# A change to a kernel

A Trainium2 kernel in raw Bass. Each change is traced through the code before it is run; then its result is given, and at the end why.

## The inputs

From the reference program:

~~~python
D_MODEL = 1024
BATCH = 1
SEQ = 512
DEPTH = 2
HEAD_DIM = 64
EPS = 1e-6
NEG_INF = -1e30
A_HEADS = 8
A_BRANCHES = ((128, 1), (512, 4), (2048, 16))
T5_BUCKETS = 32
T5_MAX_DIST = 1024
B_HEADS = 8
B_Q_RANK = 768
B_KV_RANK = 256
B_NOPE = 64
B_ROPE = 32
B_V = 64
ROPE_BASE = 10000.0
ATTN_BLOCK = 128
C_GROUPS = 8
C_GROUP_W = 64
C_CHUNK = 128
C_WIDTH = C_GROUPS * C_GROUP_W
D_HEADS = 8
GRID_W = 64
NA_ROWS = 8
NA_COLS = 16
FFN_HIDDEN = -(-8 * D_MODEL // (3 * 256)) * 256
A_WIDTH = A_HEADS * HEAD_DIM
D_WIDTH = D_HEADS * HEAD_DIM
EVEN_IN = 3 * A_WIDTH + B_Q_RANK + B_KV_RANK + B_ROPE
EVEN_MIX = A_WIDTH + B_HEADS * B_V
ODD_IN = 2 * C_WIDTH + 3 * D_WIDTH
ODD_MIX = C_WIDTH + D_WIDTH
N_EVEN = (DEPTH + 1) // 2
N_ODD = DEPTH // 2
DEPTH_2 = 1
HEAD_SIZE = 64
D_RWKV = D_MODEL
N_HEADS_RWKV = D_RWKV // HEAD_SIZE
DECAY_RANK = 64
AAA_RANK = 64
GATE_RANK = 128
VRES_RANK = 32
D_CONV = D_MODEL
CONV_WIDTH = 31
D_FF = 4 * D_MODEL
RMS_EPS = 1e-6
LN_EPS = 1e-5
DEPTH_3 = 1
def setup_inputs(seed=0):
    out = dict(first_inputs(seed))
    for name, value in second_inputs(seed + 1).items():
        if name != "x":
            out[name + "_2"] = value
    for name, value in third_inputs(seed + 2).items():
        if name != "x":
            out[name + "_3"] = value
    return out
def setup_inputs(seed=0):
    import zlib
    import numpy as np
    out = dict(_drawn_inputs(seed))
    spreads = {}
    factors = {'w_decay_up_2': 5.265,
     'k_k_2': 2.712,
     'gn_gain_2': 4.637,
     'gn_bias_2': 8.0,
     'conv_b_2': 8.0,
     'conv_ln_gain_2': 4.426,
     'conv_ln_bias_2': 8.0,
     'rel_bias_3': 6.65,
     'norm_mix_g_3': 3.576,
     'm_conv_w_3': 3.237,
     'm_conv_b_3': 200.0,
     'm_norm_g_3': 27.861,
     'da_lambda_3': 8.0,
     'da_norm_g_3': 25.915,
     'norm_ffn_g_3': 4.461,
     'ffn_conv_b_3': 4.79,
     'norm_ple_g_3': 200.0,
     'w_ple_gate_3': 28.744,
     'norm_final_g_3': 24.369,
     'p_3': 8.0,
     'w_ple_3': 8.0}
    for name, (base, spread) in spreads.items():
        noise = np.random.default_rng([zlib.crc32(name.encode()), seed]).standard_normal(out[name].shape)
        drawn = base * np.exp(spread * noise) if base else spread * noise
        out[name] = __import__('jax').numpy.asarray(drawn.astype(out[name].dtype))
    for name, factor in factors.items():
        out[name] = (out[name] * factor).astype(out[name].dtype)
    return out
~~~

## The kernel

This version passes the check below. Parts that the changes do not touch are left out, as marked.

~~~python
import math
from contextlib import ExitStack
import numpy as np
import concourse.bass as bass
from concourse import mybir
F32 = mybir.dt.float32
F32R = mybir.dt.float32r
ACT = mybir.ActivationFunctionType
ALU = mybir.AluOpType
AX = mybir.AxisListType.X
P = 128
S = 512
ST = S // P
D = 1024
DT = D // P
HD = 64
# ... lines 17 to 30 left out
        self.sem = ctx.enter_context(nc.semaphore(name))
# ... lines 32 to 85 left out
SQ = dict(ident=0, ones=1, flip=2, headones=3)
NTOP = 4
MASK = dict(upper=0, upper_incl=1, lev0=2, lev1=3, lev2=4, lev3=5, lev4=6, lev5=7, lev0t=8, eye=9)
NMASK = 10
VECS = [("norm_mix0", 8), ("norm_mix1", 8), ("norm_ffn0", 8), ("norm_ffn1", 8), ("q_gain", 6), ("kv_gain", 2),
        ("final1", 8), ("b_s", 8), ("norm_mix_2", 8), ("norm_ffn_2", 8), ("ada_b", 48), ("mu", 26), ("w0", 8), ("a0", 8),
# ... lines 92 to 98 left out
def build(nc, a, out, scratch, stop=None):
    top = ExitStack()
    with top:
        counts = []
        def sem(name, step=1, credit=0):
# ... lines 104 to 137 left out
        turned = sem("turned")
# ... lines 139 to 145 left out
        mixed = sem("mixed", credit=8)
# ... lines 147 to 159 left out
        mq = {n: sem("mq_" + n, 16 if n == "table" else 1) for n in ("table", "sq", "sum", "lo", "stat", "root", "ready", "kpe")}
        gated = sem("gated")
        mp = {n: sem("mp_" + n, 16 if n in ("stored", "rows", "last_rows", "band") else 1) for n in
              ("hi", "lo", "made", "took", "pre", "log", "e4", "stored", "conv", "rows", "last_rows", "band", "bcol_t")}
        en = {n: sem("en_" + n) for n in ("turned", "p_t", "ple", "rounded", "cut", "stat", "root", "scaled", "sg", "sig", "xdone", "sq", "sum", "y", "col", "rcol",
                                          "out_act", "out_dve")}
        mx = {n: sem("mx_" + n, 16 if n in ("spilled", "back") else 1) for n in ("both", "stat", "root", "shaped", "hi", "lo", "rounded", "cut", "act", "dve", "glu", "prod", "own", "zsum", "mean",
# ... lines 167 to 170 left out
        mg = dict(words=mq["table"], root=mq["root"], wt=en["turned"], wt_took=mp["took"], sub=mx["centered"], vn=en["scaled"], mixed=mixed,
                  gated=gated, turned=turned)
# ... lines 173 to 195 left out
        bank = [top.enter_context(nc.psum_tensor(f"bank{i}", [P, S], F32)) for i in range(8)]
        def vec(name, k=0, n=1):
            return vecs[:, VOFF[name] + k:VOFF[name] + k + n] if isinstance(k, int) else vecs[:, bass.ds(k + VOFF[name], n)]
        plan = []
        def projection(n, load, dmas=1):
            plan.append(dict(n=n, load=load, dmas=dmas, at=len(plan), s0=0, split=True, fresh=False, words=SLAB))
# ... lines 202 to 235 left out
        def tail_on_act(act, n, gain, both=None):
# ... lines 237 to 249 left out
        def tail_on_pool(pool, both=None):
# ... lines 251 to 273 left out
        def project(g, lo, hi=None, src=None, cut_here=(), scalar=None, vector=None, kts=None, group=1, tiles=None, mode="ch", cols=None,
# ... lines 275 to 316 left out
            def pe_slab(pe, j, i=None):
# ... lines 318 to 334 left out
                if shape and i is None and j == 0:
                    for k in range(nk):
                        pe.wait_ge(cut_acts.sem, cut_acts.done(k))
                        for m in range(4):
                            wc = slice(m * P, (m + 1) * P)
# ... lines 340 to 345 left out
                for m, size in enumerate(sizes):
# ... lines 347 to 352 left out
                    for k in order:
# ... lines 354 to 356 left out
                        if mode_of(j) == "ch":
                            to, wc, ac = ps[0:size, :], slice(off, off + size), slice(0, None)
                        else:
                            to, wc, ac = ps[:, 0:width], slice(0, width), slice(m * P, (m + 1) * P)
# ... lines 361 to 408 left out
            def cut_slab(dve, j, i=None):
                k0, nk = kts(j)
                words = nk * width_of(j)
                whole, high, low = (buf[:, slot_of(j), 0:words] for buf in (ring, ring_hi, ring_cut))
                here(dve, j, i)
                if slab_pre:
                    slab_pre(dve, j, ring[:, slot_of(j), 0:words])
# ... lines 416 to 418 left out
            def cut_ahead(dve):
                slot, words = nxt["s0"], nxt["words"]
                used = len([j for j in range(n) if slot_of(j) == slot])
                whole, high, low = (buf[:, slot, 0:words] for buf in (ring, ring_hi, ring_cut))
# ... lines 423 to 426 left out
            def slab_halves():
                words = kts(0)[1] * width_of(0)
                return slice(0, words // 2), slice(words // 2, words)
# ... lines 430 to 617 left out
        def tiled_operands(ctx, q_pair, k_pair, scale, home=None):
# ... lines 619 to 633 left out
            return dict(parts=(q_hi, k_hi, q_lo, k_lo), act=part_on_act, dve=part_on_dve, n=2)
        def wide_operands(parts, q_pair, k_pair, scale):
# ... lines 636 to 648 left out
            return dict(parts=(q_hi, k_hi, q_lo, k_lo), act=part_on_act, dve=part_on_dve, n=2)
        def pair_attention(ops, v_of, out_of, probs, probs_t, factor, biased=None, band=None, staged_first=False, beneath=None, each_pair=None,
# ... lines 651 to 654 left out
            with ExitStack() as ctx:
# ... lines 656 to 659 left out
                heads = [slice(0, 64), slice(64, 128)]
                with nc.Block() as block:
                    @block.tensor
                    def _(pe):
                        def score(s):
# ... lines 665 to 667 left out
                            own = slice(b * P, (b + 1) * P)
# ... lines 669 to 689 left out
                        def mix(s):
# ... lines 691 to 701 left out
                            last.then_inc(mixed.sem, 1)
# ... lines 703 to 722 left out
                    def _(dve):
# ... lines 724 to 738 left out
                        def copy(s):
                            dve.wait_ge(pturned.sem, pturned.done(2 * s + 1))
                            dve.wait_ge(mixed.sem, mixed.freed(s, 2))
# ... lines 742 to 749 left out
                        def finish(i):
                            dve.wait_ge(mixed.sem, mixed.done(B * i + B - 1))
# ... lines 752 to 781 left out
                    def _(act):
# ... lines 783 to 791 left out
                        def copy(s):
                            act.wait_ge(pturned.sem, pturned.done(2 * s))
                            act.wait_ge(mixed.sem, mixed.freed(s, 2))
# ... lines 795 to 830 left out
                for c in (copied_act, copied_dve, mixed):
# ... lines 832 to 835 left out
        def causal_attention(pairs, v_of, vdim, store, band, ops, at, beneath, last_band, act_extra, dve_extra):
            U, AHEAD = 8, 2
            with ExitStack() as ctx:
                probs, probs_t, biased = at
                q_hi, k_hi, q_lo, k_lo = ops["parts"]
                heads = [slice(0, 64), slice(64, 128)]
# ... lines 842 to 854 left out
                with nc.Block() as block:
                    @block.tensor
                    def _(pe):
                        def score(i, b):
                            if b == 0:
                                pe.wait_ge(staged.sem, staged.done(i))
                            own = slice(b * P, (b + 1) * P)
# ... lines 862 to 873 left out
                        def mix(i, u):
# ... lines 875 to 879 left out
                            last.then_inc(mixed.sem, 1)
# ... lines 881 to 893 left out
                    def _(dve):
# ... lines 895 to 903 left out
                        def finish(i, u):
                            dve.wait_ge(mixed.sem, mixed.done(i * U + u))
# ... lines 906 to 924 left out
                    def _(act):
# ... lines 926 to 931 left out
                        def copy(i, u):
                            act.wait_ge(pturned.sem, pturned.done(i * U + u))
                            act.wait_ge(mixed.sem, mixed.freed(i * U + u, 2))
# ... lines 935 to 954 left out
                for c in (scored, maxed, exped, pturned, pcopied, mixed, outdone):
# ... lines 956 to 971 left out
        def split_k(w, chunks, cols=1024):
            starts = [sum(chunks[:c]) for c in range(len(chunks))]
            g = listed([plain(w, chunks[c], c0, 512, starts[c]) for c0 in range(0, cols, 512) for c in range(len(chunks))])
            g["words"] = chunks[0] * 512
# ... lines 976 to 1036 left out
        with ExitStack() as ctx:
# ... lines 1038 to 1042 left out
            gain0 = lambda k: vec("norm_mix0", k)
            halves = [slice(0, SLAB // 2), slice(SLAB // 2, SLAB)]
            with nc.Block() as block:
                @block.sync
                def _(sp):
                    half_x = [slice(0, D // 2), slice(D // 2, D)]
# ... lines 1049 to 1068 left out
                def _(pe):
                    pe.wait_ge(loaded.sem, loaded.done(1))
                    for k in range(DT):
# ... lines 1072 to 1075 left out
                        last.then_inc(turned.sem, 1)
                    pe.wait_ge(padded.sem, padded.done(5))
                    for n, (c0, heads) in enumerate(((0, 8), (0, 8), (8, 4), (8, 4))):
                        pe.wait_ge(dve_took.sem, dve_took.done(n))
                        nc.tensor.matmul(bank[n][0:heads, :], table[:, c0:c0 + heads], onehot[:, n // 2, n % 2 * S:n % 2 * S + S],
                                         start=True, stop=True).then_inc(turned.sem, 1)
                @block.vector
                def _(dve):
                    dve.wait_ge(vecs_here.sem, vecs_here.done(0))
                    for k in range(DT):
                        dve.wait_ge(turned.sem, turned.done(k))
# ... lines 1087 to 1091 left out
                    for n, heads in enumerate((8, 8, 4, 4)):
                        dve.wait_ge(turned.sem, turned.done(DT + n))
                        cols = slice(n % 2 * S, n % 2 * S + S)
# ... lines 1095 to 1126 left out
            turned.advance(DT + 4)
            dve_took.advance(DT)
            dve_half.advance(4)
        def cut_beneath(g, tiles, after=None):
            slot = g["s0"]
            halves = [slice(0, SLAB // 2), slice(SLAB // 2, SLAB)]
# ... lines 1133 to 1160 left out
        def ending(gain):
# ... lines 1162 to 1165 left out
            def until(eng, name, n):
                eng.wait_ge(en[name].sem, en[name].done(n))
# ... lines 1168 to 1173 left out
            words = ring[:, s0, :]
            p_tok = words[:, 0:ST * 256].rearrange("p (t c) -> p t c", t=ST)
            w_ple = words[:, ST * 256:ST * 256 + 2 * D].rearrange("p (k c) -> p k c", k=2)
            P_TILES, PLE, GATE, OUT = range(0, 2), range(2, 10), range(10, 18), range(18, 26)
            tile_of = lambda q: bank[q % BANKS]
            with ExitStack() as ctx:
                p_t, ple, sg, otok = sb(ctx, "p_t", [P, 2, S]), sb(ctx, "ple", [P, DT, S]), sb(ctx, "sg3", [P, DT, S]), sb(ctx, "otok", [P, ST, D])
                sq_last = work[:, 0, :]
                with nc.Block() as block:
                    @block.sync
                    def _(sp):
                        sp.wait_ge(tile_done.sem, tile_done.done(DT - 1))
                        issue(sp, g_end, 2, (0, slot_of(2)))
                        for n in range(2 * ST):
                            until(sp, *out_done(n))
                            t, c = n % ST, slice(n // ST * S, n // ST * S + S)
# ... lines 1190 to 1192 left out
                    def _(pe):
# ... lines 1194 to 1197 left out
                        for k in P_TILES:
                            for t in range(ST):
                                last = nc.tensor.transpose(tile_of(k)[:, t * P:(t + 1) * P], p_tok[:, t, k * P:(k + 1) * P], ident)
                            last.then_inc(en["turned"].sem, 1)
# ... lines 1202 to 1242 left out
                    def _(act):
# ... lines 1244 to 1249 left out
                        act.activation(r_row, bank[6][:], ACT.Sqrt, bias=eps[:, 0:1], scale=1.0 / D).then_inc(en["root"].sem, 1)
# ... lines 1251 to 1277 left out
                    def _(dve):
# ... lines 1279 to 1287 left out
                        for k in P_TILES:
                            until(dve, "turned", k)
                            dve.tensor_copy(p_t[:, k, :], tile_of(k)[:]).then_inc(en["p_t"].sem, 1)
                        cut_slab(1)
                        until(dve, "root", 0)
# ... lines 1293 to 1317 left out
        def heads_to_channels(t, ss, factor, take, first=None, then=None, pe_first=None):
            with nc.Block() as block:
# ... lines 1320 to 1332 left out
                def _(dve):
# ... lines 1334 to 1346 left out
                    for k in range(4):
                        dve.wait_ge(turned.sem, turned.done(k))
# ... lines 1349 to 1352 left out
                def _(pe):
                    if pe_first:
                        pe_first(pe)
                    for k in range(4):
# ... lines 1357 to 1360 left out
                        last.then_inc(turned.sem, 1)
# ... lines 1362 to 1367 left out
            turned.advance(4)
# ... lines 1369 to 1371 left out
        def mlstm(conv, rows, tri, bcol, cum, mv, o_tok, loads, ss, dump):
            MHD = 128
            with ExitStack() as ctx:
# ... lines 1375 to 1389 left out
                with nc.Block() as block:
                    @block.tensor
                    def _(pe):
# ... lines 1393 to 1401 left out
                        def mix(i, u):
# ... lines 1403 to 1407 left out
                            last.then_inc(mixed.sem, 1)
# ... lines 1409 to 1422 left out
                    def _(dve):
# ... lines 1424 to 1445 left out
                        def finish(i, u):
                            c = slice(u, u + 1)
                            dve.wait_ge(mixed.sem, mixed.done(i * ST + u))
                            dve.tensor_scalar(o_tok[:, u, bass.ds(i * MHD, MHD)], o_ps[u % 2][:, 0:MHD], absden[:, c], None, ALU.mult).then_inc(outdone.sem, 1)
                        def head(i, last):
                            for u in range(ST):
# ... lines 1452 to 1455 left out
                                if u % 2 == 0:
                                    two_factors(slice(u, u + 2))
# ... lines 1458 to 1468 left out
                    def _(act):
# ... lines 1470 to 1475 left out
                        def copy(i, u):
                            act.wait_ge(pturned.sem, pturned.done(i * ST + u))
                            act.wait_ge(mixed.sem, mixed.freed(i * ST + u, 2))
                            act.activation(probs_t[:, u % 2, 0:keys(u)], pt_ps[u % 2][:, 0:keys(u)], ACT.Copy).then_inc(pcopied.sem, 1)
                        def square(n):
                            i, u = n // ST, n % ST
                            act.wait_ge(outdone.sem, outdone.done(n))
                            square_sum(act, o_tok[:, u, i * MHD:(i + 1) * MHD], ss[:, u * 4 + i:u * 4 + i + 1], dump)
# ... lines 1484 to 1508 left out
                for c in (scored, maxed, exped, weighed, pturned, pcopied, mixed, outdone, pool_did):
# ... lines 1510 to 1516 left out
        def rwkv(rkv, a_t, ld, gate):
            TURNS, LEV, G = S // LCH, 5, range(2)
            per = dict(kk=1, k2=1, rks=1, keysq=1, keysum=1, ss=1, rn=1, made=1, spread=1, bonsum=1, bon=1, ba=2, ba_took=2, ab=1,
                       ab_sb=1, yinit=1, ka=2, mk_took=2, tr=3, tr_sb=3, c=LEV, p=2 * LEV, p_sb=2 * LEV, yy=2 * LEV, y=2 * LEV, w=2, w_sb=2, u=2, u_sb=2,
                       h=2, h_sb=2, y_out=1, yc=1, ysq=1, var=1, rstd=1, yn=1, turn=1, out=1, fin=1)
            def until(eng, name, t, n=None):
                if t >= 0:
                    eng.wait_ge(rk[name].sem, rk[name].done(t * per[name] + (per[name] - 1 if n is None else n)))
            with ExitStack() as ctx:
# ... lines 1526 to 1547 left out
                heads = [slice(0, 64), slice(64, 128)]
                halves = [slice(0, SLAB // 2), slice(SLAB // 2, SLAB)]
                PP, UU, VV, Y, N = bank[0:2], bank[2:4], bank[4:6], bank[6], bank[7]
                def tok(t):
                    return slice(t * LCH, (t + 1) * LCH)
# ... lines 1553 to 1576 left out
                def per_head(name):
                    return vec(name, 0, DT).unsqueeze(2).broadcast_to([P, DT, LCH])
# ... lines 1579 to 1583 left out
                with nc.Block() as block:
                    @block.tensor
                    def _(pe):
# ... lines 1587 to 1613 left out
                        def turned(to, src):
# ... lines 1615 to 1626 left out
                        for T in range(TURNS + 1):
# ... lines 1628 to 1647 left out
                            if new:
# ... lines 1649 to 1651 left out
                                turned(PP[1], a_of(T)).then_inc(rk["tr"].sem, 1)
# ... lines 1653 to 1656 left out
                            if new:
                                until(pe, "ab_sb", T)
                                turned(PP[0], l_of(T)).then_inc(rk["tr"].sem, 1)
# ... lines 1660 to 1663 left out
                            if new:
                                until(pe, "tr_sb", T, 0)
                                turned(PP[1], v_of(T)).then_inc(rk["tr"].sem, 1)
                            for l in range(LEV if new else 0):
# ... lines 1668 to 1680 left out
                                if l == 4 and t >= 0:
                                    until(pe, "yn", t)
                                    until(pe, "bon", T + 1 if T + 1 < TURNS else T)
                                    turned(N, yc).then_inc(rk["turn"].sem, 1)
# ... lines 1685 to 1692 left out
                            if not new:
                                until(pe, "yn", t)
                                until(pe, "out", t - 1)
                                turned(N, yc).then_inc(rk["turn"].sem, 1)
                    @block.vector
                    def _(dve):
# ... lines 1699 to 1721 left out
                        def center(t):
# ... lines 1723 to 1725 left out
                            dve.tensor_scalar(mean[:], mean[:], 1.0 / HD, None, ALU.mult)
# ... lines 1727 to 1820 left out
                    def _(act):
# ... lines 1822 to 1841 left out
                        def logs(t):
                            until(act, "var", t)
                            act.activation(var[:], var[:], ACT.Ln, bias=eps[:, 2:3], scale=1.0 / HD)
# ... lines 1845 to 1905 left out
                    def _(pool):
# ... lines 1907 to 1929 left out
                        pool.tensor_scalar(rest[:], vec("k_a", 0, DT), -1.0, 1.0, ALU.mult, ALU.add)
# ... lines 1931 to 1960 left out
                for name, n in per.items():
# ... lines 1962 to 2021 left out
        def mixing_front(z, gl, rkv, lo, keep, r_final, ld, a_t):
# ... lines 2023 to 2052 left out
            def until(eng, name, n):
                eng.wait_ge(mx[name].sem, mx[name].done(n))
# ... lines 2055 to 2076 left out
            with nc.Block() as block:
# ... lines 2078 to 2089 left out
                def _(pe):
# ... lines 2091 to 2107 left out
                    for q, (sl, m, kind, t) in enumerate(tiles):
# ... lines 2109 to 2118 left out
                        if sl == NS:
# ... lines 2120 to 2122 left out
                            c = slice(m * P, (m + 1) * P)
# ... lines 2124 to 2133 left out
                def _(act):
# ... lines 2135 to 2143 left out
                    def silu_of(k):
                        until(act, "scaled", k)
                        act.activation(z[:, k, :], z[:, k, :], ACT.Silu, bias=vec("ln_bias", k)).then_inc(mx["silu"].sem, 1)
                    until(act, "stat", 0)
                    act.activation(r_both, stat[1][:], ACT.Sqrt, bias=eps[:, 3:4], scale=1.0 / D).then_inc(mx["root"].sem, 1)
                    until(act, "stat", 1)
                    act.activation(r_final, stat[0][:], ACT.Sqrt, bias=eps[:, 0:1], scale=1.0 / D).then_inc(mx["root"].sem, 1)
# ... lines 2151 to 2154 left out
                    for q, (sl, m, kind, t) in enumerate(tiles):
                        ps = bank[q % BANKS]
                        if q in act_of:
# ... lines 2158 to 2168 left out
                            elif kind == "w":
                                last = act.activation(ld[:, t, :], ps[:], ACT.Sigmoid, bias=vec("w0", t))
                            elif kind == "a":
                                last = act.activation(a_t[:, t, :], ps[:], ACT.Sigmoid, bias=vec("a0", t))
                            else:
                                last = act.activation(out_of(kind, t, m)[:, 1:S], ps[:, 0:S - 1], ACT.Copy, scale=vec("mu", mu_of(kind, t, m)))
# ... lines 2175 to 2194 left out
                def _(dve):
# ... lines 2196 to 2201 left out
                    COST = dict(tap=0.8, slot=5.45, cut=4.1, mix=0.76, glu=0.75)
                    def convolve(all_left=False):
                        while steps and steps[0][0] in ready and (all_left or spare[0] >= COST["tap"]):
                            n, t, start = steps.pop(0)
                            spare[0] -= COST["tap"]
                            w, away = vec("conv_w", n + t * 8), TAPS - 1 - t
                            if start:
                                dve.drain()
                            if away == 0:
                                last = dve.tensor_scalar(z[:, n, :], gl[:, n, :], w, vec("conv_b", n), ALU.mult, ALU.add)
# ... lines 2212 to 2216 left out
                    def late(dve, step):
# ... lines 2218 to 2221 left out
                        elif step <= 2:
                            for k in range(4 * step - 4, 4 * step):
                                dve.scalar_tensor_tensor(z[:, k, :], z[:, k, :], vec("ln_gain", k), row, ALU.mult, ALU.mult).then_inc(mx["scaled"].sem, 1)
                    dve.scalar_tensor_tensor(sum_both, sum_x, EPS, sum_fx, ALU.mult, ALU.add).then_inc(mx["both"].sem, 1)
                    dve.tensor_tensor(mod[:], mod[:], vec("ada_b", 0, 48), ALU.add)
                    dve.tensor_scalar(keep[:], vec("mu", 0, 26), -1.0, 1.0, ALU.mult, ALU.add)
                    dve.memset(rkv[:, :, 0:1], 0.0)
                    dve.drain()
                    dve.scalar_tensor_tensor(gain_m, mod[:, 8:16], 1.0, vec("norm_mix_2", 0, DT), ALU.add, ALU.mult)
                    dve.scalar_tensor_tensor(gain_f, mod[:, 32:40], 1.0, vec("norm_ffn_2", 0, DT), ALU.add, ALU.mult)
                    dve.drain()
                    dve.tensor_tensor(gain_fm, gain_m, vec("final1", 0, DT), ALU.mult)
                    dve.tensor_tensor(gain_23, vec("final2", 0, DT), vec("norm_mix_3", 0, DT), ALU.mult)
                    until(dve, "root", 0)
# ... lines 2236 to 2246 left out
                    until(dve, "root", 1)
                    dve.reciprocal(r_final, r_final)
                    dve.drain()
                    for k in range(DT):
                        dve.scalar_tensor_tensor(x[:, k, :], x[:, k, :], vec("final1", k), r_final, ALU.mult, ALU.mult).then_inc(mx["xr"].sem, 1)
# ... lines 2252 to 2321 left out
            for name, n in dict(both=1, stat=4, root=2, shaped=DT, hi=DT, lo=DT, rounded=HALVES * (NS - 1), cut=HALVES * (NS - 1), act=len(act_of),
                                dve=len(dve_of), own=DT, partsum=1, zsum=1, mean=1, centered=DT, sq=DT, sqsum=DT - 1, var=1, scaled=DT, silu=DT, xr=DT,
                                spilled=DT, lo_in=1, lo_act=1).items():
                mx[name].advance(n)
        def gated_ffn(g_gu, g_down, tail, with_modulation=False):
            with ExitStack() as ctx:
# ... lines 2328 to 2352 left out
                def gu_act(act, j):
                    if j == 0:
                        act.activation(c_act[:], vec("c", 0, DT), ACT.Silu)
# ... lines 2356 to 2404 left out
                def both_squares(act):
                    for n in range(DT):
# ... lines 2407 to 2410 left out
                        act.activation(ada_w[:, n % 2, :] if n else sum_fx, x[:, n, :], ACT.Square, scale=vec("final1", n)).then_inc(both_sq.sem, 1)
# ... lines 2412 to 2418 left out
                down_background(g_down, hidden, hidden_cut, hidden_hi,
                                dict(sp_body=down_sp, act_body=down_act, pool_body=down_pool, pe_body=down_pe, pe_wait=down_pe_wait, dve_body=down_dve,
# ... lines 2421 to 2427 left out
        with lay0:
            with ExitStack() as ctx:
# ... lines 2430 to 2432 left out
                def until(eng, name, n):
                    eng.wait_ge(mq[name].sem, mq[name].done(n))
                def c_gain(k):
                    return vec("q_gain", k) if k < 6 else vec("kv_gain", k - 6)
                def swapped_columns(dve, j, words):
                    if j == 5:
                        v = words.rearrange("p (k c) -> p k c", k=DT)
# ... lines 2440 to 2442 left out
                    if j in (8, 9):
                        v = words.rearrange("p (n c) -> p n c", c=P)
# ... lines 2445 to 2470 left out
                def c_on_act(act, j):
# ... lines 2472 to 2478 left out
                    if j == 3:
# ... lines 2480 to 2482 left out
                        act.activation(rkv_col[:], bank[3][:, 0:ST], ACT.Sqrt, bias=eps[:, 0:1], scale=1.0 / 256).then_inc(mq["root"].sem, 1)
# ... lines 2484 to 2492 left out
                def c_on_dve(dve, j):
# ... lines 2494 to 2504 left out
                    if j == 4:
                        until(dve, "table", 0)
                        until(dve, "root", 0)
# ... lines 2508 to 2523 left out
                def roots_read(pe, j, m):
                    if j == 4 and m == 1:
                        until(pe, "root", 0)
# ... lines 2527 to 2543 left out
                for name, n in dict(table=1, sq=DT, sum=6, lo=DT, stat=1, root=1, ready=1, kpe=1).items():
# ... lines 2545 to 2551 left out
            ops_a = tiled_operands(lay0, lambda i: q_a[:, i, :], lambda i: k_a_[:, i, :], HD ** -0.5)
# ... lines 2553 to 2559 left out
            pair_attention(ops_b, lambda i, m, t: v_b[:, t, (i * 2 + m) * HD:(i * 2 + m + 1) * HD], lambda i: c_hi_f[:, 4 + i, :],
# ... lines 2561 to 2565 left out
                if i == 0:
                    dve.wait_ge(bands_a.sem, bands_a.done(-1))
            cut_act, cut_dve, cut_over = cut_beneath(g_ev_out, [(c_hi_f[:, k, :], c_hi[:, k, :], c_qkv_cut[:, k, :]) for k in range(4, 8)])
            pair_attention(ops_a, lambda i, m, t: v_a[:, t, (i * 2 + m) * HD:(i * 2 + m + 1) * HD], lambda i: q_a[:, i, :],
                           h[:, 0:4, :], h_hi_f[:, 4:8, :], c_hi_f[:, 0:2, :], biased=h[:, 4:8, :], band=lambda i, m: band_a[i * 2 + m],
                           staged_first=True, beneath=next_slab, act_extra=cut_act, dve_extra=cut_dve, band_here=band_a_here)
            cut_over()
            project(g_ev_out, [b[:, k, :] for b, n in ((q_a_cut, 0), (c_hi, 4)) for k in range(n, n + 4)], [c_qkv_cut[:, k, :] for k in range(8)],
                    src=[b[:, k, :] for b, n in ((q_a, 0), (c_hi_f, 4)) for k in range(n, n + 4)],
                    cut_here=range(4), k_order=[4, 5, 6, 7, 0, 1, 2, 3], vector=add_to_x, tail=lambda k: vec("norm_ffn0", k))
        gated_ffn(g_gu0, g_down0, lambda k: vec("norm_mix1", k))
        with ExitStack() as lay1:
            mix, mix_cut = sb_both(lay1, "mix1", [P, 8, S])
            uv_c, uv_cut = sb_both(lay1, "uv_c", [P, 2 * ST, S])
            u_c, v_c = uv_c[:, 0:ST, :], uv_c[:, ST:2 * ST, :]
            q_d, k_d, v_d = (sb(lay1, n_, [P, 4, S]) for n_ in ("q_d", "k_d", "v_d"))
            o_tok = sb(lay1, "o_tok1", [P, ST, S])
            near = lay1.enter_context(ExitStack())
            band = pool_words[:, 0:8 * BAND].rearrange("p (h j) -> p h j", h=8)
            colmask = sb(near, "colmask", [P, 64])
            ops_d = tiled_operands(near, lambda i: q_d[:, i, :], lambda i: k_d[:, i, :], HD ** -0.5)
            with ExitStack() as ctx:
                w_s, w_st = (sb(ctx, n_, [P, 8, P]) for n_ in ("w_s", "w_st"))
                v_gain = sb(ctx, "v_gain", [P, S])
                mean, var = sb(ctx, "mean", [P, ST]), sb(ctx, "var", [P, ST])
                last_slot = (g_od_in["s0"] + g_od_in["n"] - 1) % 2
                assert last_slot
                early_heads = range(0, 4)
                def until(eng, name, n):
                    eng.wait_ge(mg[name].sem, mg[name].done(n))
                def keep_od(act, j, m, ps, n, s):
                    if j == 0:
                        return act.activation(u_c[:, m, :], ps[:], ACT.Gelu_apprx_tanh, scale=r_col[:, m:m + 1])
                    if j == 1:
                        return act.activation(v_c[:, m, :], ps[:], ACT.Gelu_apprx_tanh, scale=r_col[:, m:m + 1], accum_out=mean[:, m:m + 1])
                    return act.activation(v_d[:, m, :], ps[:], ACT.Copy, scale=r_col[:, m:m + 1])
                def words_here(sp, j):
                    if j == 1:
                        sp.dma_start(w_s[:], a["od_w_s"].rearrange("g i j -> i g j")).then_inc(mg["words"].sem, 16)
                        sp.dma_start(v_gain[:], bass.AP(tensor=a["od_v_gain"].tensor, offset=0, ap=[[0, P], [1, S]])).then_inc(mg["words"].sem, 16)
                        sp.dma_start(colmask[:], a["c_colmask"]).then_inc(bands_here.sem, 16)
                def bands_of(sp, heads):
                    for hd in heads:
                        for r in range(2):
                            sp.dma_start(band[64 - 64 * r:128 - 64 * r, hd, :].rearrange("p (a c) -> p a c", c=64),
                                         bass.AP(tensor=grid_rows.tensor, offset=hd * 15 * 127 + (1 - r) * 127,
                                                 ap=[[1, 64], [127, 14], [1, 64]])).then_inc((bands_here if hd in early_heads else padded).sem, 16)
                def late_bands(sp, last_use):
                    last_use(last_slot)
                    bands_of(sp, [hd for hd in range(8) if hd not in early_heads])
                def turn_weights(pe, j):
                    if j == 3:
                        until(pe, "words", 1)
                        for g in range(8):
                            last = nc.tensor.transpose(bank[6 + g // 4][:, g % 4 * P:g % 4 * P + P], w_s[:, g, :], ident)
                            if g % 4 == 3:
                                last.then_inc(mg["wt"].sem, 1)
                def weights_taken(pe, j, m):
                    if j == 3 and m >= 2:
                        until(pe, "wt_took", m - 2)
                def gating_on_act(act, j):
                    if j == 3:
                        for n in range(2):
                            until(act, "wt", n)
                            act.activation(w_st[:, 4 * n:4 * n + 4, :].rearrange("p g q -> p (g q)"), bank[6 + n][:], ACT.Copy).then_inc(mg["wt_took"].sem, 1)
                        for t in range(ST):
                            until(act, "sub", t)
                            act.activation(o_tok[:, t, :], v_c[:, t, :], ACT.Square, accum_out=var[:, t:t + 1])
                        act.drain()
                        act.activation(var[:], var[:], ACT.Sqrt, bias=eps[:, 0:1], scale=1.0 / S).then_inc(mg["root"].sem, 1)
                def gating_on_dve(dve, j):
                    if j == 3:
                        dve.wait_ge(act_took.sem, act_took.done(7))
                        dve.tensor_scalar(mean[:], mean[:], 1.0 / S, None, ALU.mult)
                        dve.drain()
                        for t in range(ST):
                            dve.tensor_scalar(v_c[:, t, :], v_c[:, t, :], mean[:, t:t + 1], None, ALU.subtract).then_inc(mg["sub"].sem, 1)
                    if j == 4:
                        until(dve, "root", 0)
                        dve.reciprocal(var[:], var[:])
# ... lines 2646 to 2671 stand in the diff
                    for n in range(2):
                        ops_d["dve"](dve, 0, n)
                def turned_out(act):
                    for k in (0, 2):
                        until(act, "turned", k)
                        act.activation(mix[:, k, :], bank[k][:], ACT.Copy)
                    for n in range(2):
                        ops_d["act"](act, 0, n)
                def mask_early(pool):
                    pool.wait_ge(bands_here.sem, bands_here.done(8))
                    for hd in early_heads:
                        masked_band(pool, band[:, hd, :], colmask).then_inc(pool_did.sem, 1)
                project(g_od_in, hcut, hhi, rms=True, scalar=keep_od, scalar_tiles=lambda j: () if j in (2, 3) else (0, 1, 2, 3),
                        vector=lambda dve, j, m, ps, n, s: dve.tensor_tensor((q_d, k_d)[j - 2][:, m, :], ps[:], r_row, ALU.mult),
                        vector_tiles=lambda j: (0, 1, 2, 3) if j in (2, 3) else (), mode=lambda j: "ch" if j in (2, 3) else "tok", cols=lambda j: 512,
# ... lines 2687 to 2693 stand in the diff
                pool.wait_ge(padded.sem, padded.done(7))
                for hd in range(4, 8):
                    masked_band(pool, band[:, hd, :], colmask).then_inc(pool_did.sem, 1)
            def band_d_here(dve, i):
                dve.wait_ge(pool_did.sem, pool_did.done(2 * i + 1))
            cut_act, cut_dve, cut_over = cut_beneath(g_od_out, [(mix[:, k, :], mix_cut[:, k, :], uv_cut[:, k, :]) for k in range(4)], after=3 * 8 - 1)
            pair_attention(ops_d, lambda i, m, t: v_d[:, t, (i * 2 + m) * HD:(i * 2 + m + 1) * HD], lambda i: mix[:, 4 + i, :],
                           h[:, 0:4, :], h_hi_f[:, 4:8, :], o_tok[:, 0:2, :], biased=h[:, 4:8, :], band=lambda i, m: band[:, i * 2 + m, :],
                           staged_first=True, act_extra=cut_act, dve_extra=cut_dve, band_here=band_d_here, masked=mask_late)
            cut_over()
            padded.advance(8)
            pool_did.advance(8)
            near.close()
            project(g_od_out, [mix_cut[:, k, :] for k in range(8)], [uv_cut[:, k, :] for k in range(8)], src=[mix[:, k, :] for k in range(8)],
                    cut_here=range(4, 8), vector=add_to_x, tail=lambda k: vec("norm_ffn1", k))
        gated_ffn(g_gu1, g_down1, None, with_modulation=True)
        late = ExitStack()
        with ExitStack() as blk2:
            with ExitStack() as lay2:
                z, z_cut = sb_both(lay2, "z", [P, DT, S])
                gate_a = sb(lay2, "gate_a", [P, DT, S])
                rkv, rkv_cut = sb_both(lay2, "rkv", [P, 3 * DT, S])
                a_t = h_hi_f
                ld = h
                lo = work[:, 0:2, :]
                with ExitStack() as ctx:
                    keep, r_final = sb(ctx, "keep", [P, 26]), sb(ctx, "r_final", [P, S])
                    mixing_front(z, gate_a, rkv, lo, keep, r_final[:], ld, a_t)
                rwkv(rkv, a_t, ld, gate_a)
                def x_back(sp, j):
                    if j == 1:
                        for k in range(DT):
                            sp.dma_start(x[:, k, :], spill(k)).then_inc(mx["back"].sem, 16)
                def add_modulated(dve, j, m, ps, n, s):
                    if n == 0:
                        dve.wait_ge(mx["back"].sem, mx["back"].done(DT - 1))
                    return dve.scalar_tensor_tensor(x[:, n, :], ps[:], mod[:, 16 + n:17 + n], x[:, n, :], ALU.mult, ALU.add)
                def squares_on_act(act):
                    for k in range(DT):
                        act.wait_ge(dve_took.sem, dve_took.done(k))
                        if k >= 3:
                            act.wait_ge(tail_sum.sem, tail_sum.done(k - 3))
                        act.activation(work[:, k % 2, :] if k else sqsum, x[:, k, :], ACT.Square).then_inc(tail_sq.sem, 1)
                        act.activation(h[:, k, :], x[:, k, :], ACT.Copy, scale=gain_f[:, k:k + 1])
                        if k == DT - 2:
                            act.activation(r_col[:, 0:1], eps[:, 0:1], ACT.Sqrt)
                    act.wait_ge(summed.sem, summed.done(0))
                    act.activation(r_row, bank[0][:], ACT.Sqrt, bias=eps[:, 0:1], scale=1.0 / D)
                def squares_on_pool(pool):
                    pool.wait_ge(tail_sq.sem, tail_sq.done(0))
                    for k in range(1, DT - 1):
                        pool.wait_ge(tail_sq.sem, tail_sq.done(k))
                        pool.tensor_tensor(sqsum, sqsum, work[:, k % 2, :], ALU.add)
                        pool.drain().then_inc(tail_sum.sem, 1)
                def squares_on_pe(pe):
                    pe.wait_ge(dve_took.sem, dve_took.done(0))
                    pe.wait_ge(tail_sum.sem, tail_sum.done(DT - 3))
                    nc.tensor.matmul(bank[0][:], ones, sqsum, start=True, stop=False)
                    pe.wait_ge(tail_sq.sem, tail_sq.done(DT - 1))
                    nc.tensor.matmul(bank[0][:], ones, work[:, (DT - 1) % 2, :], start=False, stop=True).then_inc(summed.sem, 1)
                project(g_out2, [rkv_cut[:, k, :] for k in range(DT)] + [z_cut[:, k, :] for k in range(DT)], [rkv_cut[:, DT + k, :] for k in range(2 * DT)],
                        src=[rkv[:, k, :] for k in range(DT)] + [z[:, k, :] for k in range(DT)], cut_here=range(2 * DT), kts=g_out2["kts"], group=2,
                        vector=add_modulated, sp_body=x_back, act_tail=squares_on_act, pool_tail=squares_on_pool, pe_tail=squares_on_pe)
                mx["back"].advance(DT)
                tail_sq.advance(DT)
                tail_sum.advance(DT - 2)
                summed.advance(1)
            s_one = sb(late, "s_one", [P, S])
            r_square = h[:, DT - 1, :]
            gain3 = lambda k: gain_23[:, k:k + 1]
            with ExitStack() as ctx:
                hidden, hidden_cut = sb_both(ctx, "hidden2", [P, FF2 // P, S])
                extra_f, extra = sb_both(ctx, "hidden_hi", [P, 8, S])
                def relu_sq(act, j, m, ps, n, s):
                    act.activation(work[:, m, :], ps[:], ACT.Relu)
                    act.drain()
                    return act.activation(hidden[:, n, :], work[:, m, :], ACT.Square)
                def add_shift(dve, k):
                    last = dve.scalar_tensor_tensor(h[:, k, :], r_row, mod[:, 24 + k:25 + k], h[:, k, :], ALU.mult, ALU.add)
                    if k == DT - 1:
# ... lines 2774 to 2787 left out
                project(g_ff_out, [hidden_cut[:, k, :] for k in range(FF2 // P)],
                        [(extra, h_hi, extra, hidden_cut)[k // 8][:, k % 8, :] for k in range(FF2 // P)], src=[hidden[:, k, :] for k in range(FF2 // P)],
                        cut_here=range(8, FF2 // P), kts=lambda j: (j // 2 * 8, 8), outer=True,
                        vector=add_result, dve_first=square_factor, tail=gain3, both=dict(one=s_one[:], gain=lambda k: vec("final2", k), tmp=(extra_f[:, 0, :], extra_f[:, 1, :])))
        MH, MD = 4, 128
        with ExitStack() as lay3:
            (hm, hm_cut), (hd_t, hd_cut) = sb_both(lay3, "hm", [P, MH, S]), sb_both(lay3, "hd", [P, MH, S])
            r_keep = sb(lay3, "r_keep", [P, S])
            with ExitStack() as mid:
# ... lines 2797 to 2799 left out
                with ExitStack() as ctx:
# ... lines 2801 to 2808 left out
                    o_tok = qk[:, 0:ST, 0:S]
# ... lines 2810 to 2818 left out
                    def until(eng, name, n):
                        eng.wait_ge(mp[name].sem, mp[name].done(n))
# ... lines 2821 to 2872 left out
                    def prepare_on_dve(dve, j):
                        if j == 2:
# ... lines 2875 to 2881 left out
                            for t in range(ST):
                                c = slice(t * P, (t + 1) * P)
# ... lines 2884 to 2891 left out
                        else:
                            t = j - 3
                            for k in range(8):
                                if t == 0:
                                    last = dve.tensor_scalar(conv[k], qk[:, k, 0:S], vec("m_conv_w", k), vec("m_conv_b", k), ALU.mult, ALU.add)
                                else:
                                    last = dve.scalar_tensor_tensor(conv[k], qk[:, k, t:t + S], vec("m_conv_w", t * 8 + k), conv[k], ALU.mult, ALU.add)
# ... lines 2899 to 2925 left out
                    mlstm(conv, [[row_home[i][:, start[u]:start[u] + wide[u]] for u in range(ST)] for i in range(MH)], tri, bcol, cum, mv, o_tok, last_loads, ss, dump[:])
                    loaded.advance(1)
                    for name, n in dict(hi=1, lo=1, made=1, took=1, pre=1, log=1, e4=1, stored=ST, conv=8, rows=1, last_rows=1).items():
# ... lines 2929 to 2945 left out
                    heads_to_channels(o_tok, ss, 1.0, lambda dve, k, ps: dve.scalar_tensor_tensor(hm[:, k, :], ps[:], vec("m_norm", k), mo[:, k, :],
# ... lines 2947 to 2950 left out
                with ExitStack() as ctx:
                    gate_slot = g_gates3["s0"]
                    o_tok = sb(ctx, "o_tok3", [P, ST, S])
                    turned_probs = sb(ctx, "turned_probs", [P, 4, S])
                    eighths = [slice(n * SLAB // 8, (n + 1) * SLAB // 8) for n in range(8)]
# ... lines 2956 to 2958 left out
                    ops_3 = tiled_operands(ctx, lambda i: dq[:, i, :], lambda i: dk[:, i, :], HD ** -0.5, home=hd_cut)
# ... lines 2960 to 2963 left out
                    def head_squares(act, i, u):
# ... lines 2965 to 2968 left out
                        for m in (n - 4,) if n < 31 else (27, 29, 31):
                            if m >= 0 and m % 2:
                                act.wait_ge(outdone.sem, outdone.done(m))
                                c, t = m // 8, m % 8 // 2
                                square_sum(act, o_tok[:, t, c * P:(c + 1) * P], ss[:, t * 4 + c:t * 4 + c + 1], dump[:])
# ... lines 2974 to 2997 left out
                    def subtract(dve, i, u, ps, r):
# ... lines 2999 to 3002 left out
                        return dve.scalar_tensor_tensor(o_tok[:, u // 2, bass.ds(i * P, P)], ps[:, 0:P], r2[:], first[:], ALU.mult, ALU.add)
# ... lines 3004 to 3007 left out
                    heads_to_channels(o_tok, ss, 1.0 - LAM_INIT, lambda dve, k, ps: dve.tensor_scalar(in_tiles(hd_t[:, k, :]), backward(ps[:]), vec("da_norm", k), None, ALU.mult),
# ... lines 3009 to 3016 left out
            def gate3(act, j):
                for m in range(4 if j < 4 else 0):
                    act.wait_ge(dve_took.sem, dve_took.done(j * 4 + m))
                    act.activation(gates[:, j * 4 + m, :], gates[:, j * 4 + m, :], ACT.Sigmoid).then_inc(gated.sem, 1)
            def final_x(dve, j):
# ... lines 3022 to 3024 left out
                if j < 4:
                    for k in range((j - 2) * 4, (j - 2) * 4 + 4):
                        dve.scalar_tensor_tensor(x[:, k, :], x[:, k, :], vec("final2", k), s_one[:], ALU.mult, ALU.mult)
            def gate_or_join(dve, j, m, ps, n, s):
                if j < 4:
                    return dve.tensor_tensor(gates[:, n, :], ps[:], r_keep[:], ALU.mult)
                dve.wait_ge(gated.sem, gated.done(n - 16))
# ... lines 3032 to 3038 left out
            gated.advance(16)
            project(g_out3, [gates_cut[:, k, :] for k in range(DT)], [gates_cut[:, 8 + k, :] for k in range(DT)], src=[gates[:, k, :] for k in range(DT)],
                    cut_here=range(DT), vector=add_to_x, tail=lambda k: vec("norm_ffn_3", k))
        late.close()
        with ExitStack() as ctx:
# ... lines 3044 to 3053 left out
            def conv_up(dve, j, m, ps, n, s):
# ... lines 3055 to 3057 left out
                dve.tensor_scalar(cv[:, m, :], prev[:, m, 0:S], vec("f_conv_w", tile), vec("f_conv_b", tile), ALU.mult, ALU.add)
                for t in range(1, 3):
                    dve.drain()
                    last = dve.scalar_tensor_tensor(cv[:, m, :], prev[:, m, t:t + S], vec("f_conv_w", tile + t * 2 * HT), cv[:, m, :], ALU.mult, ALU.add)
# ... lines 3062 to 3079 left out
            down(g_down3, hidden, hidden_cut, hidden_hi, lambda k: vec("norm_ple_3", k))
        ending(lambda n: vec("final3", n))
def pack(v):
    return v.reshape(-1, P).T
def prepare(inputs):
    f = {n: np.asarray(v) for n, v in inputs.items()}
    vec = {"norm_mix0": f["norm_mix"][0], "norm_mix1": f["norm_mix"][1], "norm_ffn0": f["norm_ffn"][0], "norm_ffn1": f["norm_ffn"][1],
           "q_gain": f["ev_q_gain"], "kv_gain": f["ev_kv_gain"], "final1": f["final_gain"], "b_s": f["od_b_s"],
# ... lines 3088 to 3094 left out
    arrays = {"vecs": np.concatenate([pack(vec[n]) for n, _ in VECS], axis=1)}
# ... lines 3096 to 3108 left out
    return {n: np.ascontiguousarray(v) for n, v in arrays.items()}
def program(nc, arrays, stop=None):
    views = {n: nc.dram_tensor("in_" + n, v.shape, mybir.dt.from_np(v.dtype), kind="ExternalInput").ap() for n, v in arrays.items()}
# ... lines 3112 to 3116 left out
def kernel(**inputs):
# ... lines 3118 to 3122 left out
    r = _run(nc, [{"in_" + n: v for n, v in arrays.items()}], core_ids=[0])
    return r.results[0]["out"].reshape(1, S, D)
~~~

## The check

Each version is built for the chip and then run in the instruction-level simulator with its race detector on. The run must end, and the outputs must be finite and agree with the reference within bounds. A version can fail by a data race, a semaphore race, a deadlock, NaN or inf, wrong values, a read of memory that it has not written, or a refusal by the build. The simulator fills memory that was never written with NaN and refuses most reads of bytes that still belong to an earlier tile. The race detector takes semaphore waits and drains, with what follows from them, as order. Queue order serves between TensorE's matmuls and transposes, except in the row-tile case below; on another engine it does not order a compute instruction's write after an earlier compute instruction's read, whatever the distance. It also counts as data races, when nothing orders them, two engines on one PSUM bank and 32-partition quadrant, reads included; two matmuls from different row tiles of one tiling mode into one bank and quadrant; and two Pool instructions in which different Q7 cores both read or both write the same 16 partitions, the cores being counted from each operand's start partition. A wait on an engine's compute instruction covers its earlier compute instructions. Most reads of SBUF or PSUM bytes last written under another tensor's name are refused, padding included.

## Change 1, to the kernel above

~~~diff
--- before.py
+++ after.py
@@ -2646,26 +2646,24 @@
                         dve.drain()
                         for t in range(ST):
                             dve.scalar_tensor_tensor(v_c[:, t, :], v_c[:, t, :], var[:, t:t + 1], v_gain[:], ALU.mult, ALU.mult).then_inc(mg["vn"].sem, 1)
+                def mixed_of(g):
+                    return bank[4 + g // 2][:, g % 2 * ST * HD:(g % 2 + 1) * ST * HD].rearrange("p (t c) -> p t c", t=ST)
                 def mix_and_turn(pe):
                     pe.wait_ge(dve_took.sem, dve_took.done(7))
-                    for t in range(ST):
-                        until(pe, "vn", t)
-                        for g in range(8):
-                            last = nc.tensor.matmul(bank[4 + t][:, g * HD:(g + 1) * HD], w_st[:, g, :], v_c[:, t, g * HD:(g + 1) * HD], start=True, stop=True)
-                        last.then_inc(mg["mixed"].sem, 1)
+                    until(pe, "vn", ST - 1)
+                    for g in range(8):
+                        nc.tensor.matmul(mixed_of(g), w_st[:, g, :], v_c[:, :, g * HD:(g + 1) * HD], start=True, stop=True).then_inc(mg["mixed"].sem, 1)
                     pe.wait_ge(act_took.sem, act_took.done(11))
-                    until(pe, "gated", ST - 1)
                     for k in range(4):
+                        until(pe, "gated", 2 * k + 1)
                         for t in range(ST):
                             last = nc.tensor.transpose(bank[k][:, t * P:(t + 1) * P], o_tok[:, t, k * P:(k + 1) * P], ident)
                         last.then_inc(mg["turned"].sem, 1)
                 def gate(dve):
-                    for t in range(ST):
-                        until(dve, "mixed", t)
-                        for g in range(8):
-                            c = slice(g * HD, (g + 1) * HD)
-                            last = dve.scalar_tensor_tensor(o_tok[:, t, c], bank[4 + t][:, c], vec("b_s", g), u_c[:, t, c], ALU.add, ALU.mult)
-                        last.then_inc(mg["gated"].sem, 1)
+                    for g in range(8):
+                        c = slice(g * HD, (g + 1) * HD)
+                        until(dve, "mixed", g)
+                        dve.scalar_tensor_tensor(o_tok[:, :, c], mixed_of(g), vec("b_s", g), u_c[:, :, c], ALU.add, ALU.mult).then_inc(mg["gated"].sem, 1)
                     for k in (1, 3):
                         until(dve, "turned", k)
                         dve.tensor_copy(mix[:, k, :], bank[k][:])
@@ -2687,7 +2685,7 @@
                         sp_body=words_here, sp_last=lambda sp: bands_of(sp, early_heads), sp_end=late_bands, pe_body=turn_weights, pe_wait=weights_taken,
                         act_body=gating_on_act, dve_body=gating_on_dve, pe_tail=mix_and_turn, dve_tail=gate, act_tail=turned_out,
                         pool_tail=mask_early)
-                for name, n in dict(words=2, wt=2, wt_took=2, sub=ST, root=1, vn=ST, mixed=ST, gated=ST, turned=4).items():
+                for name, n in dict(words=2, wt=2, wt_took=2, sub=ST, root=1, vn=ST, mixed=8, gated=8, turned=4).items():
                     mg[name].advance(n)
             bands_here.advance(9)
             def mask_late(pool):
~~~

### Trace

1. The diff, hunk by hunk.
- Hunk 1a adds `mixed_of(g)`: bank `4 + g // 2`, columns `g % 2 * 256` to `(g % 2 + 1) * 256`, viewed as [128, 4, 64].
- Hunk 1b, `mix_and_turn` on TensorE: 32 matmuls of 64 columns (bank `4 + t`) become 8 matmuls, one per group g, with moving operand `v_c[:, :, g*64:(g+1)*64]`. One wait on `vn` replaces four. `mg["mixed"]` gets 8 increments instead of 4. The wait on `gated` moves into the transpose loop as `2 * k + 1`.
- Hunk 1c, `gate` on VectorE: a loop over g, with `until(dve, "mixed", g)`, a read of `mixed_of(g)` and `u_c[:, :, c]`, a write of `o_tok[:, :, c]`, and 8 increments of `gated`.
- Hunk 2: `advance` of `mixed` and `gated` goes from 4 to 8.

2. Layout of `mixed_of`, with ST = 4 and HD = 64, so ST*HD = 256.
- g=0: bank 4, columns 0..255. g=1: bank 4, columns 256..511.
- g=4: bank 6, columns 0..255. g=5: bank 6, columns 256..511.
- g=7: bank 7, columns 256..511.
Each output is 256 fp32, 1 KiB, inside one 2 KiB bank. Banks 4 to 7 exist in `range(8)`. Two groups now share each bank.

3. Operands and values. The stationary `w_st[:, g, :]` is [128, 128]. The moving operand is [128, 4, 64] with step 512 elements between the t blocks, inside one partition row of `uv_c` (8*512 elements), so dim 0 alone gives the partitions. The element count, 256, matches the output. Output element (i, t, c) is the sum over j of `w_st[j, g, i] * v_c[j, t, g*64 + c]`, the same sum as before at another PSUM address. In `gate`, `o_tok[:, :, c]`, `mixed_of(g)` and `u_c[:, :, c]` are all [128, 4, 64] in (t, c) order. One tensor input lies in PSUM, and `vec("b_s", g)` is a [128, 1] scalar. The arithmetic is unchanged.

4. Does the second `start=True` in a bank spoil the first group? The Trainium skill, PSUM — Partial Sum Buffer, states that a first matmul clears the written-bits of the whole bank but leaves the data in place. Matmul 1 clears the bits over columns 0..255 of bank 4; no later matmul accumulates there, since each has `start=True, stop=True`. The data of group 0 stays readable, and this suspicion closes.

5. Inputs of the matmuls. `until(pe, "vn", ST - 1)` waits for `vn.done(3)`, the fourth `scalar_tensor_tensor` on `v_c`. A wait on an engine's compute instruction covers its earlier compute instructions, so all four t blocks are scaled before matmul 0. For `w_st`: the ScalarE copies precede the Sqrt that increments `root`; VectorE waits `until(dve, "root", 0)` before the `vn` writes. That chain also orders the ScalarE reads of banks 6 and 7 and the Square writes into `o_tok` before the new accesses. Closed by `until(pe, "vn", ST - 1)`.

6. Counts. `mixed` is incremented once per g, 8 times, and advanced by 8; `gated` likewise. The bodies of `done` and `advance` are left out. `until(dve, "mixed", g)` for g = 0..7 and `until(pe, "gated", 2k+1)` for 1, 3, 5, 7 all lie within the 8 increments. `mg["mixed"]` is the shared `mixed` made with `credit=8`; the meaning of the credit is in lines left out. TensorE issues all 8 matmuls without waiting on `gate`, and the loop over g in `gate` waits only on them, so no cycle appears between the two.

7. Transposes. Trip k reads `o_tok[:, t, k*128:(k+1)*128]`, the columns of groups 2k and 2k+1. k=0 needs g=0,1 and waits `gated.done(1)`; k=2 needs g=4,5 and waits `done(5)`; k=3 waits `done(7)`. Each covers both writers. The transposes write banks 0..3 while VectorE reads banks 5..7, which are different banks. Earlier readers of banks 0..3: `dve_took.done(7)` and `act_took.done(11)` are still waited on before the first transpose. The copies out of `bank[k]` wait on `turned` k; ScalarE takes banks 0 and 2, VectorE banks 1 and 3. ScalarE's copy of bank 0 may now overlap `gate` trips 2..7, which touch banks 5..7, `o_tok` and `u_c`, not `mix`. No conflict arises here.

8. Removed waits. The per-t `vn` waits are replaced by the strongest of them. The old `until(pe, "gated", ST - 1)` returns as `done(7)` before the last transposes. The old `until(dve, "mixed", t)` released VectorE onto bank `4 + t` only after the last of the 8 matmuls into that bank, since `last.then_inc` followed the inner loop; TensorE then wrote only other banks. That pairing of wait and whole bank is what the next step tests.

9. Does VectorE read a bank while TensorE may still write it? TensorE runs `matmul(mixed_of(g), ...).then_inc(mg["mixed"].sem, 1)` for g = 0..7 with no wait inside the loop.
- Trip g=0 on VectorE: `until(dve, "mixed", 0)` passes after matmul 0 (first increment). It reads bank 4, columns 0..255, partitions 0..127.
- Matmul 1 writes bank 4, columns 256..511, partitions 0..127. No wait makes the read follow matmul 1, since only the first increment is required. No wait makes matmul 1 follow the read either: the first `gated` wait on TensorE comes after all 8 matmuls.
- Trip g=1 waits for the second increment; bank 4 has no later writer in the loop, so this trip is ordered.
- Trip g=4 reads bank 6 after the fifth increment; matmul 5 into bank 6 is unordered with it. Trips g=2 (bank 5) and g=6 (bank 7) repeat the pattern against matmuls 3 and 7.
The columns are disjoint, but the Trainium skill, PSUM — Partial Sum Buffer, warns that two engines on the same bank and quadrant collide even at different addresses, and advises guarding by bank. The check counts two engines on one bank and 32-partition quadrant as a data race. All four quadrants overlap here. The later even trips gain no order from earlier ones: trip 2 has observed only increments 1 to 3, and matmul 3 gives the fourth. The pair of `gate` trip 0 and matmul 1 is unordered on every schedule.

10. Space. No SBUF or PSUM tensor is added; every column read by `gate` is written by its own matmul before the matching wait passes.

11. Weighing. Shapes, values, counts and the transpose waits hold (steps 3 to 7). The fault of step 9 follows from printed lines alone: VectorE reads half of bank 4 after one increment of `mixed` while TensorE's matmul 1 writes the other half with nothing between them, and the same holds for banks 5, 6 and 7. A refusal of the 3-D matmul operands by the build would come earlier, but no printed line or rule points to one. The forecast is a PSUM bank conflict reported as a data race, first at bank 4 between `gate` trip 0 and matmul 1.

Verdict before the run: it fails with a data race (chance of passing: 6 in 100).

### Result

The version failed with a data race.

~~~text
PsumBankConflict: PSUM bank conflict (core 0): DVE READ(bank4) and the earlier PE WRITE(bank4) both use PSUM bank 4, partitions 0-31, and nothing orders them: the earlier instruction is PE instruction #3755 and engine DVE is only synchronized with PE instructions through #3754.
Prior Instruction I-5644 :  PE Matmult out=[dt.float32@bank4_set+256:[[512, 128], [1, 256]]] in=[dt.float32@uv_c_5085_set+2112:[[4096, 128], [512, 4], [1, 64]], dt.float32@w_st_5094_set+128:[[1024, 128], [1, 128]]] start_tensor_calc=True stop_tensor_calc=True tile_size=(128, 128) tile_position=(0, 0)  update:S[mixed]++1
Current Instruction I-5775 : DVE TensorScalarPtr wait:S[mixed]>=41 out=[dt.float32@o_tok1_5089_set:[[2048, 128], [512, 4], [1, 64]]] in=[dt.float32@bank4_set:[[512, 128], [1, 256]], dt.float32@vecs_83_set+48:[[746, 128], [1, 1]], dt.float32@uv_c_5085_set:[[4096, 128], [512, 4], [1, 64]]] op0=AluOpType.add reverse0=False op1=AluOpType.mult reverse1=False apply_transpose=False is_tensor_scalar_addr=False is_scalar_tensor_tensor=True is_tensor_tensor_scan=False negate_second_output=False  update:S[gated]++1
~~~

## Trying a fix

Step 9 found this: DVE's read of bank4 on `mixed>=41` is `gate` trip 0, and PE #3755 (columns from 256) is matmul 1. A repair must make each even trip wait for its bank's second matmul; the wait in `gate` alone supplies that for banks 4 to 7.

~~~diff
--- before.py
+++ after.py
@@ -2663,5 +2663,5 @@
                     for g in range(8):
                         c = slice(g * HD, (g + 1) * HD)
-                        until(dve, "mixed", g)
+                        until(dve, "mixed", g // 2 * 2 + 1)
                         dve.scalar_tensor_tensor(o_tok[:, :, c], mixed_of(g), vec("b_s", g), u_c[:, :, c], ALU.add, ALU.mult).then_inc(mg["gated"].sem, 1)
                     for k in (1, 3):
~~~

Trips 0 and 1 now wait for increment 2, trips 6 and 7 for increment 8, so no bank is read before its last matmul. The highest index stays 7, all counts stay at 8, and TensorE's matmuls wait on no trip of `gate`, so no cycle arises. The remaining risk is a fault hidden behind the first, such as ScalarE's earlier `ops_d` work after `turned` 2, whose body is left out; a pass is likely. Chance of passing: 91 in 100.

The patched version passed the check.

The run confirms that waiting for matmul `g // 2 * 2 + 1` orders all reads of banks 4 to 7 after their writes, and no second fault appeared; the patched version was not run on a chip. The wait in `gate` is not the only possible repair, although the try says that a repair must be of that form: a wait of each odd matmul on `gated` of the even trip before it would order the same pair from the other side (not run). The patch cures the fault and keeps the eight matmuls, the eight increments and the early transposes. It gives up only the overlap of each even trip with its bank's second matmul, which was the fault itself.

## Why change 1 failed

The rule that decides is the check's: two engines on one PSUM bank and 32-partition quadrant need an order, whatever the columns. The Trainium skill, PSUM — Partial Sum Buffer, advises the same guard. Before the change, `last.then_inc(mg["mixed"].sem, 1)` followed all eight matmuls into `bank[4 + t]`, so `until(dve, "mixed", t)` covered every write of the bank that VectorE then read.

A chip would be harmed whenever the two accesses overlap in time (not run): that page reports a collision error and wrong reads even at disjoint columns.

The trace in hindsight. Step 9 decided it. Step 6 rested on left-out lines (`done`, `advance`, the meaning of `credit=8`); step 7 relied on `dve_took.done(7)` and `act_took.done(11)`, whose increments inside `project` stand in left-out lines, while the chain of step 5 through `root` and `vn` is printed. The failing result settles the doubt of step 11: the build accepted the operand `[[4096, 128], [512, 4], [1, 64]]`. The conflicts forecast for banks 5, 6 and 7 were not reported separately; the patched version guards them with the same wait as bank 4. It keeps `mixed=8, gated=8` and the `2 * k + 1` waits, and passed with them. No second fault was named.

To carry over. When a change repacks matmul outputs so that several share a PSUM bank and moves the semaphore increments, check each VectorE or ScalarE access of a bank, read or write, against every matmul into that bank and quadrant, not only against the matmul that wrote its columns. Each such pair needs an order, in which either the access waits for the matmul or the matmul waits for the access.
